# A change to a kernel

A Trainium2 kernel in raw Bass. Each change is traced through the code before it is run; then its result is given, and at the end why.

## The inputs

From the reference program:

~~~python
D_MODEL = 2048
BATCH = 1
SEQ = 256
DEPTH = 1
HEAD_DIM = 128
N_HEADS = D_MODEL // HEAD_DIM
N_FOX_HEADS = N_HEADS // 2
N_NSA_HEADS = N_HEADS - N_FOX_HEADS
NSA_GROUP = 4
NSA_KV_HEADS = N_NSA_HEADS // NSA_GROUP
D_MIX = (N_FOX_HEADS + N_NSA_HEADS) * HEAD_DIM
CMP_BLOCK = 32
CMP_STRIDE = 16
SLC_BLOCK = 64
SLC_TOPK = 16
WINDOW = 512
Q_BLOCK = 128
D_FF = -(-8 * D_MODEL // (3 * 256)) * 256
RMS_EPS = 1e-6
NEG_INF = -1e30
FORCE_SCORE = 1e9
FOX_W = N_FOX_HEADS * HEAD_DIM
NSA_W = N_NSA_HEADS * HEAD_DIM
KV_W = NSA_KV_HEADS * HEAD_DIM
IN_SPLITS = (FOX_W, FOX_W, FOX_W, N_FOX_HEADS, NSA_W, KV_W, KV_W, KV_W, KV_W, KV_W, KV_W, 3 * N_NSA_HEADS)
IN_WIDTH = sum(IN_SPLITS)
N_ATTN_HEADS = 8
ATTN_WIDTH = N_ATTN_HEADS * HEAD_DIM
N_CONV_GROUPS = 8
CONV_CH = N_CONV_GROUPS * HEAD_DIM
MIX_WIDTH = ATTN_WIDTH + CONV_CH
IN_COLS = 3 * ATTN_WIDTH + 2 * CONV_CH
CONV_K = 31
MOBA_BLOCK = 256
MOBA_TOPK = 3
Q_CHUNK = 128
N_MOD = 6
LN_EPS = 1e-5
NEG_INF_2 = -1e30
def setup_inputs(seed=0):
    out = dict(first_inputs(seed))
    for name, value in second_inputs(seed + 1).items():
        if name != "x":
            out[name + "_2"] = value
    return out
def setup_inputs(seed=0):
    import zlib
    import numpy as np
    out = dict(_drawn_inputs(seed))
    spreads = {}
    factors = {'attn_norm': 4.545,
     'fox_q_norm': 8.0,
     'fox_k_norm': 8.0,
     'nsa_q_norm': 8.0,
     'cmp_k_norm': 8.0,
     'slc_k_norm': 8.0,
     'win_k_norm': 8.0,
     'cmp_pos_k': 28.553,
     'cmp_pos_v': 7.786,
     'ffn_norm': 3.858,
     'mix_pre_g_2': 8.0,
     'mix_post_g_2': 181.127,
     'conv_b_2': 57.04,
     'conv_ln_g_2': 171.843,
     'conv_ln_b_2': 179.377,
     'ffn_pre_g_2': 182.105,
     'ffn_post_g_2': 200.0}
    for name, (base, spread) in spreads.items():
        noise = np.random.default_rng([zlib.crc32(name.encode()), seed]).standard_normal(out[name].shape)
        drawn = base * np.exp(spread * noise) if base else spread * noise
        out[name] = __import__('jax').numpy.asarray(drawn.astype(out[name].dtype))
    for name, factor in factors.items():
        out[name] = (out[name] * factor).astype(out[name].dtype)
    return out
~~~

## The kernel

This version passes the check below. Parts that the changes do not touch are left out, as marked.

~~~python
def build_two_blocks(nc, io, out):
    import concourse.bass as bass
    from concourse import mybir
    from contextlib import ExitStack
    import itertools
    F32, F32R = mybir.dt.float32, mybir.dt.float32r
    ACT = mybir.ActivationFunctionType
    ALU = mybir.AluOpType
    AX = mybir.AxisListType
    P = 128
    T, D = io["x"].shape[1], io["x"].shape[2]
    TT = T // P
# ... lines 13 to 18 left out
    CW = 512
# ... lines 20 to 38 left out
    def chunk(w, n0, st, prev=None, k0=0, nu=NU, n_step=0, ada=None, **more):
        c = dict(w=w, n0=n0, n_step=n_step, st=st, prev=prev, k0=k0, nu=nu, C=pos["C"], U=pos["U"],
                 R=pos["R"], ada=None, keep=pending.pop() if pending else None, **more)
        if ada is not None and ada["half"] == 1:
            pending.append(dict(kind=ada["kind"], dst=ada["dst"], row=ada["row"]))
# ... lines 44 to 61 left out
    prev = None
# ... lines 63 to 65 left out
        prev = cons
# ... lines 67 to 80 left out
    def ada_pair(kind, col, dst, step=0, n=1):
# ... lines 82 to 86 left out
        return [dict(kind=kind, col=col, dst=dst, blk=b, row=i, half=h, step=step) for h in range(2)]
    def out_pairs(w, dst, prev, ada, first):
        got = []
        for p in range(2):
            a = ada[p] or [None, None]
            for h in range(2):
                n = 2 * p + h
                got.append(chunk(w, n * CW, "mid", prev, ada=a[h], first=first if n == 0 else None))
                prev = ("add", dst, n, *(("sum", 1) if dst == "x" else ("gated_copy", 3)))
        return got, prev
    S_OUT1, prev = out_pairs("w_out", "x", None,
                             [ada_pair("row", 4 * CW * 2, 0), ada_pair("row", 4 * CW * 2 + CW, CW)], "mix1")
    LAST_OUT1 = prev
    def ffn(tag, dst, ada_list, f, prev=None):
# ... lines 101 to 105 left out
        for g, n in enumerate(groups):
            def pair(j, trips, prev):
# ... lines 108 to 110 left out
                elif al:
                    blocks = [al.pop(0) for _ in range(min(trips, len(al)))]
# ... lines 113 to 121 left out
                if trips > 1:
                    for k, m in (("C", 2), ("U", 2 * NU), ("R", 2 * NU)):
                        pos[k] += m * (trips - 1)
                    if a[0]:
                        pos["A"] += 8 * (trips - 1)
                        pending[0]["row"] += trips - 1
                        pending[0]["dst"] += (trips - 1) * (4 if a[0]["kind"] == "col" else CW)
# ... lines 129 to 134 left out
            while j < n:
# ... lines 136 to 139 left out
                if trips > 1:
                    body, _ = pair(j, trips, nxt)
                    steps.append(dict(loop=trips, body=body))
                else:
                    body, _ = pair(j, 1, nxt)
# ... lines 145 to 149 left out
            for p in range(2):
# ... lines 151 to 154 left out
                for h in range(2):
# ... lines 156 to 158 left out
                    how = ("copy" if dst == "y" and g == 0 else "part", None)
                    if g == len(groups) - 1:
                        how = ("sum", 2) if dst == "x" else ("gated_sum", 5)
                    prev = ("add", dst, m, *how)
# ... lines 163 to 166 left out
    S_FFN1, LAST_FFN1 = ffn("", "x", col_blocks, 0, LAST_OUT1)
# ... lines 168 to 170 left out
    MOD_AT = next(c for c in S_FFN1 if "loop" not in c and c["ada"] and c["ada"]["row"] >= N_MOD)
# ... lines 172 to 176 left out
    prev = None
# ... lines 178 to 204 left out
        prev = cons
# ... lines 206 to 218 left out
    LAST_C = {"in1": C_IN1, "out1": S_OUT1[-1]["C"] + 1, "ffn1": S_FFN1[-1]["C"] + 1,
              "in2": S_IN2[-1]["C"] + 1, "out2": S_OUT2[-1]["C"] + 1, "ffn2": S_FFN2[-1]["C"] + 1}
    LAST_U = {"ffn1": S_FFN1[-1]["U"] + S_FFN1[-1]["nu"], "ffn2": S_FFN2[-1]["U"] + S_FFN2[-1]["nu"], "in1": U_IN1, "out2": S_OUT2[-1]["U"] + NU, "in2": S_IN2[-1]["U"] + NU}
    TAIL = S_FFN2[-1]
    assert TAIL["ada"] is None and TAIL["first"] is None
    BY_TILE = {S_FFN1[-1]["C"]: 1, S_OUT2[-1]["C"]: 2, TAIL["C"]: 3}
    HEADS = {S_IN1[0]["C"]: 0, S_IN2[0]["C"]: 2 * NU, S_FFN2[0]["C"]: 3 * NU}
    EARLY_HEAD = 3
    SQUARES = [(0, 0, q) for q in range(D // CW)]
# ... lines 228 to 230 left out
    SQ_AT = {key: n + 1 for n, key in enumerate(SQUARES)}
    TURNS = [c for _, c in IN1 if c[0] != "value"] + [c for _, c in IN2 if c[0] not in ("value", "keep_a")]
    NORMED = [c for _, c in IN1 if c[0] in ("normed", "kv")]
    consumer_of = {}
    def note(steps, last):
        for s in steps:
            for trip in range(s.get("loop", 1)):
                for c in s.get("body", [s]):
                    p = c["prev"]
                    C = c["C"] + 2 * trip
# ... lines 241 to 245 left out
    note(S_FFN1, LAST_FFN1)
# ... lines 247 to 250 left out
    for C in range(len(consumer_of)):
# ... lines 252 to 270 left out
    with top:
# ... lines 272 to 280 left out
        x_res = sb("x_res", [P, TT, D])
# ... lines 282 to 405 left out
        y_acc = sb("y_acc", [P, TT, D], F32, Ds)
        gate_row2 = sb("gate_row2", [P, D], F32, Ds)
# ... lines 408 to 427 left out
        ss_act, ms_ready, std_ready, rstd_ready = (sem("ss_act"), sem("ms_ready"), sem("std_ready"),
# ... lines 429 to 431 left out
        y_gated, small_folded = sem("y_gated"), sem("small_folded")
# ... lines 433 to 473 left out
        def wait_read(eng, C, r=None):
            key, value = READ[C]
            eng.wait_ge(READ_SEM[key], at(value, r, 2))
# ... lines 477 to 495 left out
        def keep(eng, prev, t, put, done):
# ... lines 497 to 504 left out
            elif kind == "plain" and prev[1] == "kcvc":
                put(heads["kc"][:, :, cols_t], v(0, 2), 1.0)
                put(heads["vc"][:, :, cols_t], v(2, 4), 1.0).then_inc(done, 1)
            elif kind == "plain":
# ... lines 509 to 531 left out
        def _(sp):
            sp.dma_start(rows0[0:KD, :], ROWS0[0][0]).then_inc(gain_loaded, 16)
            for i, (n0, n1) in enumerate(zip(X_CUTS, X_CUTS[1:])):
                for t in range(TT):
                    sp.dma_start(x_res[:, t, n0:n1],
# ... lines 537 to 544 left out
            def load_params(i):
                for dst, src in params[3 * i:3 * i + 3]:
                    sp.dma_start(dst, src).then_inc(params_loaded, 16)
# ... lines 548 to 567 left out
            def load(c, r):
                for u in range(c["nu"]):
# ... lines 570 to 579 left out
                    ada_at = ADA_LATE if c is S_OUT2[0] else ADA_FIRST if c is S_FFN1[0] else ADA_AT
# ... lines 581 to 615 left out
            run(S_FFN1, sp, load)
# ... lines 617 to 620 left out
            sp.dma_start(gate_row2[:, :], io["ffn_post_g_2"][0].partition_broadcast(P)).then_inc(gate_loaded, 16)
            run(S_FFN2, sp, load)
            for h in range(2):
                sp.wait_ge(x_out, h + 1)
                sp.dma_start(out[0, 0:P, h * D // 2:(h + 1) * D // 2],
                             x_res[:, 0, h * D // 2:(h + 1) * D // 2]).then_inc(out_stored, 16)
            for n, (c0, c1) in enumerate(((0, 1024), (1024, 1536), (1536, D))):
                sp.wait_ge(x_out, 3 + n)
                sp.dma_start(out[0, P:T, c0:c1], x_res[:, 1, c0:c1]).then_inc(out_stored, 16)
            sp.wait_ge(out_stored, 16 * 5)
        @block.gpsimd
        def _(pool):
# ... lines 633 to 730 left out
        def _(pe):
# ... lines 732 to 743 left out
            def turn_x(i):
# ... lines 745 to 752 left out
                for c in range(KPU):
                    k = KPU * j + c
                    for t in range(TT):
                        ins = pe.transpose(TURN[i % 2][:, (c * TT + t) * P:(c * TT + t + 1) * P],
                                           x_res[:, t, k * P:(k + 1) * P], ident[:, :])
# ... lines 758 to 765 left out
            def in1_gemm(c, r):
                if c is S_IN1[1]:
                    gemm(c, r, after=lambda u: turn_params() if u == 2 else None)
                elif c is S_IN1[3]:
                    gemm(c, r, after=small_gemm)
                elif c is S_IN1[SMALL_OUT + 2]:
                    gemm(c, r, after=lambda u: cum_gemm() if u == 6 else None)
                elif c is S_IN1[-2]:
                    gemm(c, r, after=key_blocks)
                elif c is S_IN1[-1]:
# ... lines 776 to 783 left out
            def turn_raw(n, u):
# ... lines 785 to 791 left out
                for c in range(KPU):
                    k = KPU * u + c
                    for t in range(TT):
                        ins = pe.transpose(TURN[i % 2][:, (c * TT + t) * P:(c * TT + t + 1) * P],
                                           x_res[:, t, k * P:(k + 1) * P], ident[:, :])
                ins.then_inc(xn_turned, 1)
            def first_gemm(c, n):
                if n == 2:
                    wait_read(pe, S_FFN1[-1]["C"])
# ... lines 801 to 803 left out
                for u in range(2):
                    for c_, t in itertools.product(range(KPU), range(TT)):
                        k = KPU * u + c_
                        ins = pe.matmul(TURN[u][:, (c_ * TT + t) * P:(c_ * TT + t + 1) * P],
                                        x_res[:, t, k * P:(k + 1) * P], ysb[:, 1, t * P:(t + 1) * P], start=True,
# ... lines 809 to 874 left out
            def products(c, r, u, tiles):
                hi, lo = (act_hi, act_lo) if c["st"] == "act" else (mid_hi, mid_lo)
                A_, nu, U = acc(c["C"]), c["nu"], c["U"] + u
                s = U % SPLIT_SLOTS
                n = HEADS.get(c["C"])
                def part(a, w, stop=False):
                    for kk in range(KPU):
                        k = KPU * u + kk
                        for t in tiles:
                            ins = pe.matmul(A_[t][:, :], a[:, k, t * P:(t + 1) * P], w[:, s, kk, :],
# ... lines 885 to 894 left out
                for kk in range(KPU):
                    k = KPU * u + kk
                    for t in tiles:
                        h_, l_ = hi[:, k, t * P:(t + 1) * P], lo[:, k, t * P:(t + 1) * P]
                        pe.matmul(A_[t][:, :], h_, w_hi[:, s, kk, :], start=(k == 0), stop=False)
                        pe.matmul(A_[t][:, :], l_, w_hi[:, s, kk, :], start=False, stop=False)
                pe.wait_ge(lo_done, at(U + 1, r, 2 * nu))
                return part(hi, w_lo, stop=True)
            def gemm(c, r, before=lambda u: None, after=lambda u: None, units=None):
                C, nu = c["C"], c["nu"]
                by_tile = {TAIL["C"]: SPLIT_SLOTS}.get(C, 1) if C in BY_TILE else 0
                for u in units or range(nu):
# ... lines 907 to 922 left out
                    elif u == nu - by_tile:
# ... lines 924 to 950 left out
            def first_scores(j0):
                C = (C_IN1 if j0 == 0 else LAST_C["in2"])
# ... lines 953 to 992 left out
            def compress(c):
# ... lines 994 to 998 left out
                for j in range(c["nu"]):
                    U = c["U"] + j
# ... lines 1001 to 1061 left out
            gemm(S_FFN1[0], None, lambda u: pe.wait_ge(act_lo_done, NU + u + 1),
                 lambda u: turn_x(NU + u + 4) if u in (2, 3) else None)
            run(S_FFN1[1:], pe, gemm)
# ... lines 1065 to 1086 left out
        def _(act):
# ... lines 1088 to 1092 left out
            def square(i, t, q, src):
                act.activation(ysb[:, 0, :], src, ACT.Square, accum_out=sq_sum[:, i, t, q:q + 1]).then_inc(ss_act, 1)
                act.wait_ge(ss_act, SQ_AT[i, t, q])
# ... lines 1096 to 1101 left out
            def last_square(prev, C, t):
                _, dst, q, how, i = prev
                if how == "gated_copy":
# ... lines 1105 to 1108 left out
                    square(i, t, q, acc(C - 1)[t][:, :])
                else:
                    if t == 0:
                        act.wait_ge(last_added, 1 if dst == "x" else 2)
                    else:
                        wait_read(act, C - 1)
                    d = x_res if dst == "x" else y_acc
                    square(i, t, q, d[:, t, q * CW:(q + 1) * CW])
# ... lines 1117 to 1148 left out
            def in1_split(c, r):
                def before(u):
                    if c is S_IN1[0] and u > 0:
                        tile_hi(u)
                def after(u):
                    if c is S_IN1[0] and u == 0:
                        tile_hi(u)
                    if c is S_IN1[0] and u == 6:
                        load_small(0)
                    if c is S_IN1[1] and u == 5:
                        load_small(1)
                    if c is S_IN1[0] and u in (5, 7) or c is S_IN1[1] and u in (0, 1):
                        q = {5: 0, 7: 1, 0: 2, 1: 3}[u]
                        act.wait_ge(x_loaded[q + 1], 32)
                        square(0, 0, q, x_res[:, 0, q * CW:(q + 1) * CW])
                    if c is S_IN1[1] and u == 2:
                        root(0)
                        act.wait_ge(rstd_ready, 1)
                    if c is S_IN1[2] and u == 2:
                        act.wait_ge(small_loaded, 32)
                        act.activation(ws[:, :, 0, :], w_small[:, :, :], ACT.Copy).then_inc(ws_split_hi, 1)
                    if c is S_IN1[1] and u == 7:
                        act.wait_ge(cols_ready, 3)
                    if c is S_IN1[7] and 1 <= u < 5:
                        kind, ab = (u - 1) % 2, (u - 1) // 2
                        act.wait_ge(blk_add, u)
                        act.activation(blocks[kind][:, CMP_STRIDE * ab:CMP_STRIDE * (ab + 1), 0, :, :].rearrange(
                                           "p l g n -> p l (g n)"),
                                       full_of(kind).rearrange("p (l m) -> p l m", l=CMP_STRIDE), ACT.Copy).then_inc(
                            blk_hi, 1)
                    if c is S_IN1[-2] and u == 4:
                        act.wait_ge(kc_summed, 1)
                        link(act.activation(kcn[:, :], MISC[1][0:64, 2 * HD:3 * HD], ACT.Square, accum_out=kc_ss[:, 0:1]))
                        act.activation(kc_ss[:, 1:2], kc_ss[:, 0:1], ACT.Sqrt, bias=consts[0:64, 0:1],
                                       scale=1.0 / HD).then_inc(kc_std, 1)
                split(c, r, before, after=after)
            def out1_split(c, r):
                split(c, r, after=lambda u: tile_hi(NU + u - 4) if c is S_OUT1[3] and u >= 4 else None)
            def ffn1_split(c):
                def after(u):
                    if u < 2:
                        tile_hi(NU + u + 4)
                    if u >= 6:
                        tile_hi(NU + u)
                    if u == 5:
                        root(1)
                        act.wait_ge(rstd_ready, 2)
                split(c, None, after=after)
            def pre(prev, C, r):
                if prev is None:
                    return
                A_, free = acc(C - 1), acc_free[(C - 1) % 2]
                kind = prev[0]
                if kind == "gate":
                    q = prev[1]
                    if q >= 1:
                        act.wait_ge(h_ready, at(2 * q, r, 2))
# ... lines 1206 to 1220 stand in the diff
                                             A_[t][:, :], ACT.Copy, scale=rstd[:, 0, t:t + 1] if prev[1] == "fv" else 1.0)
                        if t == TT - 1:
                            ins.then_inc(free, 1)
                elif kind == "keep_a":
                    if prev[1] >= 1:
                        act.wait_ge(glu_ready, 2 * prev[1])
                    for t in range(TT):
                        ins = act.activation(a_keep[:, t, :], A_[t][:, :], ACT.Copy)
                        if t == TT - 1:
                            ins.then_inc(free, 1)
                elif kind == "glu":
                    for t in range(TT):
                        act.activation(zsb[:, t, :], A_[t][:, :], ACT.Sigmoid).then_inc(glu_sig, 1)
                elif kind == "plain":
                    i = TURNS.index(prev)
                    if i >= 1:
                        act.wait_ge(turned, i)
                    for t in range(TT):
                        ins = act.activation(ysb[:, t, :], A_[t][:, :], ACT.Copy,
                                             scale=rstd[:, 0, t:t + 1] if prev[1] == "kcvc" else 1.0)
                        if t == TT - 1:
                            ins.then_inc(free, 1)
                elif kind in ("normed", "kv"):
                    k = HPC if kind == "normed" else NSA_G
                    m = NORMED.index(prev)
                    for t in range(TT):
                        if kind == "kv":
                            act.activation(vals["vs" if prev[1] == "ks" else "vw"][:, t, :, :].rearrange(
                                "p h d -> p (h d)"), A_[t][:, NSA_G * HD:], ACT.Copy, scale=rstd[:, 0, t:t + 1])
                        for h in range(k):
                            link(act.activation(zsb[:, t, h * HD:(h + 1) * HD], A_[t][:, h * HD:(h + 1) * HD],
                                                ACT.Square, scale=rstd[:, 0, t:t + 1],
                                                accum_out=head_ss[:, t * HPC + h:t * HPC + h + 1]))
                    if m >= 1:
# ... lines 1255 to 1260 stand in the diff
                if prev[0] == "up":
                    q = prev[1]
                    k0 = at(prev[2], r, 4)
                    for t in range(TT):
                        act.wait_ge(h_turned, at(2 * q + t + 1, r, 2))
                        act.activation(mid_hi[:, bass.ds(k0, 4), t * P:(t + 1) * P],
                                       TURN[t][:, :].rearrange("p (k t) -> p k t", t=P), ACT.Copy).then_inc(
                            mid_hi_done, 1)
                    return
                i = TURNS.index(prev)
                act.wait_ge(turned, i + 1)
                keep(act, prev, 0, lambda o, s, g: act.activation(o, s, ACT.Copy, scale=g), turn_out_a)
            def product(n):
                k, g = PRODUCTS[n]
                if n == 0 or g // 4 != PRODUCTS[n - 1][1] // 4:
                    act.wait_ge(turn_out_a, TURNS.index(("glu", g // 4)) + 1)
                    act.wait_ge(turn_out_d, TURNS.index(("glu", g // 4)) + 1)
                if n >= N_TMP:
                    act.wait_ge(conv_pool, adds_through(n - N_TMP))
                act.activation(conv_tmp[:, n % N_TMP, :], uT[:, g, k:k + T], ACT.Copy,
                               scale=conv_w_cols[:, g, k:k + 1]).then_inc(conv_prod, 1)
            def split(c, r, before=lambda u: None, units=None, after=lambda u: None):
                prods = list(c.get("products", []))
                for u in units or range(c["nu"]):
                    before(u)
                    R, U = c["R"] + u, c["U"] + u
                    act.wait_ge(raw_loaded[R % RAW_SLOTS], at(16 * (R // RAW_SLOTS + 1), r, 16 * 2 * c["nu"] // 4))
                    if U >= SPLIT_SLOTS:
                        act.wait_ge(parts_used, at(U - SPLIT_SLOTS + 1, r, 2 * c["nu"]))
                    act.activation(w_hi[:, U % SPLIT_SLOTS].rearrange("p k n -> p (k n)"),
                                   raw[:, R % RAW_SLOTS].rearrange("p k n -> p (k n)"), ACT.Copy).then_inc(hi_done, 1)
                    after(u)
                    for _ in range(-(-len(prods) // (c["nu"] - u))):
# ... lines 1294 to 1299 stand in the diff
                        for t in range(TT):
                            square(4, t, q, y_acc[:, t, q * CW:(q + 1) * CW])
                    if c is S_IN1[SMALL_OUT] and u == 6:
                        act.wait_ge(cols_ready, 2)
                        act.activation(c_act[:, :], cols[:, 64:64 + KD], ACT.Silu).then_inc(c_ready, 1)
                    if c is S_IN1[SMALL_OUT + 1] and u == 6:
                        act.wait_ge(lf_d, 1)
                        link(act.activation(lf[:, 2], lf[:, 1], ACT.Exp, scale=-1.0))
                        act.activation(lf[:, 3], lf[:, 2], ACT.Ln, bias=consts[:, 2:3]).then_inc(lf_a, 1)
                        act.activation(gate_e[:, :, :], small[:, :, FOX_H:], ACT.Exp, scale=-1.0).then_inc(gate_exp, 1)
                if u == c["nu"] - 1:
                    post(c["prev"], c["C"], r)
            def early_split(c, i, j1):
                if j1 - 3 <= i < j1 - 3 + EARLY:
                    split(c, None, units=[i - (j1 - 3)])
            def attend(j0, j1, probT, row_min, row_sum, hook=lambda i: None):
                for i in range(j0, j1 + 3):
                    if i < j1:
                        for t, c0, n in ((0, 0, P), (1, P, T)):
                            act.wait_ge(reduced, 2 * i + t + 1)
                            if i - j0 >= 2:
                                act.wait_ge(p_turned, i - 1)
                            act.activation(prob_of(i)[:, c0:c0 + n], cost_of(i)[:, c0:c0 + n], ACT.Exp,
                                           bias=row_min[:, i % 2, t:t + 1], scale=-1.0,
                                           accum_out=row_sum[:, i % 2, t:t + 1]).then_inc(exped, 1)
                    if j0 + 2 <= i < j1 + 2:
                        j = i - 2
                        act.wait_ge(p_turned, j + 1)
                        if j - j0 >= 2:
                            act.wait_ge(pv_done, j - 1)
                        act.activation(probT[:, j % 2, :], bank[j % 2][:, 0:TAB], ACT.Copy).then_inc(p_out, 1)
                    if i >= j0 + 3 and JOBS[i - 3]["last"]:
                        b = JOBS[i - 3]
                        act.wait_ge(pv_done, i - 2)
                        act.activation(mid_hi[:, b["chunk"], :], bank[4 + b["o"] % 2][:, 0:T], ACT.Copy).then_inc(
                            o_hi, 1)
                    hook(i)
            act.wait_ge(tables_made, 1)
            root_table()
            act.wait_ge(gain_ready, 1)
            run_in1(act, in1_split, lambda c: split(c, None))
            act.wait_ge(cmp_shift, 1)
            act.activation(cmp_prob[:, :, :], cmp_cost[:, :, :], ACT.Exp, scale=-1.0).then_inc(cmp_exp, 1)
            def compressed(i):
                if i == 1:
                    act.wait_ge(parts_used, LAST_U["in1"])
                    pre(LAST1, C_IN1, None)
                if i == 4:
                    act.wait_ge(cmp_pT, 1)
                    act.activation(cmp_probT[:, :, :].rearrange("p h t -> p (h t)"), MISC[0][:, :],
                                   ACT.Copy).then_inc(cmp_pT_out, 1)
                early_split(S_OUT1[0], i, N_JOB1)
            attend(0, N_JOB1, probT1, row_min1, row_sum1, compressed)
            split(S_OUT1[0], None, units=range(EARLY, NU))
            run(S_OUT1[1:], act, out1_split)
            ffn1_split(S_FFN1[0])
            run(S_FFN1[1:], act, split)
# ... lines 1357 to 1398 left out
            for t in range(TT):
# ... lines 1400 to 1403 left out
                square(4, t, 3, y_acc[:, t, D - CW:D])
# ... lines 1405 to 1414 left out
        def _(dve):
# ... lines 1416 to 1420 left out
            def dot(t, q):
                cols_q = slice(q * CW, (q + 1) * CW)
                dve.tensor_tensor_reduce(zsb[:, 0, :], y_acc[:, t, cols_q], x_res[:, t, cols_q], 1.0, 0.0, ALU.mult,
                                         ALU.add, x_dot_y[:, t, q:q + 1]).then_inc(dot_done, 1)
                dve.wait_ge(dot_done, TT * q + t + 1)
            def mean_root(i):
                dve.wait_ge(ss_act, SQ_AT[i, 0 if i == 0 else TT - 1, D // CW - 1])
# ... lines 1428 to 1512 left out
            def whole(kind):
                dst, tmp = ((kcn, vcn), (vcn, kcn))[kind]
                dve.wait_ge(parts_used, CMP[kind]["U"] + 4)
                link(dve.tensor_copy(tmp[:, :], MISC[1 - kind][0:64, HD:2 * HD]))
                return dve.tensor_tensor(dst[:, :], MISC[1 - kind][0:64, 0:HD], tmp[:, :], ALU.add)
            def in1_split(c, r):
# ... lines 1519 to 1521 left out
                def after(u):
                    if c is S_IN1[0] and u == 0:
                        tile_lo(u)
                    if c is S_IN1[0] and u in (5, 7) or c is S_IN1[1] and u in (0, 1):
                        q = {5: 0, 7: 1, 0: 2, 1: 3}[u]
                        x_q = x_res[:, 1, q * CW:(q + 1) * CW]
# ... lines 1528 to 1581 left out
                        if u == 6:
                            link(dve.tensor_reduce(cmp_min[:, :], cmp_cost[:, :, :], AX.X, ALU.min))
                            dve.tensor_tensor(cmp_cost[:, :, :], cmp_cost[:, :, :],
                                              cmp_min[:, :].unsqueeze(2).to_broadcast([P, TT * NSA_H, 32]),
                                              ALU.subtract).then_inc(cmp_shift, 1)
                    if c is S_IN1[2] and u == 4:
                        dve.wait_ge(ws_split_hi, 1)
                        dve.tensor_tensor(ws[:, :, 1, :], w_small[:, :, :], ws[:, :, 0, :].bitcast(F32),
                                          ALU.subtract).then_inc(ws_split, 1)
                split(c, r, before, after)
            def out1_split(c, r):
                split(c, r, after=lambda u: tile_lo(NU + u - 4) if c is S_OUT1[3] and u >= 4 else None)
            def ffn1_split(c):
                def after(u):
                    if u < 2:
                        tile_lo(NU + u + 4)
                    if u >= 6:
                        tile_lo(NU + u)
                    if u == 5:
                        mean_root(1)
                split(c, None, after=after)
            def pre(prev, C, r):
                if prev is None:
                    return
                A_, free = acc(C - 1), acc_free[(C - 1) % 2]
                kind = prev[0]
                if kind == "up":
                    q = prev[1]
                    dve.wait_ge(sig_ready, at(2 * q + 2, r, 2))
                    if q >= 1:
                        dve.wait_ge(h_turned, at(2 * q, r, 2))
                    for t in range(TT):
                        if q < FF // CW:
                            ins = dve.scalar_tensor_tensor(zsb[:, t, :], A_[t][:, :], rstd[:, 1, t:t + 1], ysb[:, t, :],
                                                           ALU.mult, ALU.mult)
                        else:
                            ins = dve.tensor_tensor(zsb[:, t, :], A_[t][:, :], ysb[:, t, :], ALU.mult)
                        ins.then_inc(h_ready, 1)
                    return
                if kind == "add":
                    _, dst, n, how, i = prev
                    d = x_res if dst == "x" else y_acc
                    cols_n = slice(n * CW, (n + 1) * CW)
                    for t in range(TT):
                        o = d[:, t, cols_n]
                        if how == "gated_copy":
                            dve.wait_ge(ss_act, SQ_AT[i, t, n])
                            ins = dve.tensor_tensor(o, A_[t][:, :], gate_row1[:, cols_n], ALU.mult)
                        elif how == "copy":
                            ins = dve.tensor_copy(o, A_[t][:, :])
                        else:
                            ins = dve.tensor_tensor(o, A_[t][:, :], o, ALU.add)
                        if t == TT - 1:
                            ins.then_inc(free, 1)
                    if how == "gated_copy":
# ... lines 1637 to 1647 stand in the diff
                    m, i = NORMED.index(prev), TURNS.index(prev)
                    dve.wait_ge(head_std_ready, m + 1)
                    dve.reciprocal(head_rstd[:, :], head_std[:, :]).then_inc(head_sq, 1)
                    dve.wait_ge(head_sq, m + 1)
                    per_head = head_rstd[:, :].rearrange("p (t h) -> p t h", t=TT)
                    link(dve.tensor_tensor(per_head, per_head, rstd[:, 0, :].unsqueeze(2).to_broadcast([P, TT, HPC]),
                                           ALU.mult))
                    if i >= 1:
                        dve.wait_ge(turned, i)
                    for t in range(TT):
                        ins = dve.tensor_tensor(
                            ysb[:, t, 0:k * HD].rearrange("p (h d) -> p h d", d=HD),
                            A_[t][:, 0:k * HD].rearrange("p (h d) -> p h d", d=HD),
                            head_rstd[:, t * HPC:t * HPC + k].unsqueeze(2).to_broadcast([P, k, HD]), ALU.mult)
                        if t == TT - 1:
                            ins.then_inc(free, 1)
                elif kind == "glu":
                    i = TURNS.index(prev)
                    dve.wait_ge(turned, i)
# ... lines 1667 to 1672 stand in the diff
                if prev[0] == "up":
                    q = prev[1]
                    k0 = at(prev[2], r, 4)
                    for t in range(TT):
                        dve.wait_ge(mid_hi_done, at(2 * q + t + 1, r, 2))
                        dve.tensor_tensor(mid_lo[:, bass.ds(k0, 4), t * P:(t + 1) * P],
                                          TURN[t][:, :].rearrange("p (k t) -> p k t", t=P),
                                          mid_hi[:, bass.ds(k0, 4), t * P:(t + 1) * P].bitcast(F32),
                                          ALU.subtract).then_inc(mid_lo_done, 1)
                    return
                dve.wait_ge(turned, TURNS.index(prev) + 1)
                keep(dve, prev, 1, lambda o, s, g: dve.tensor_scalar(o, s, g, None, ALU.mult), turn_out_d)
            conv_n, conv_at = [0], {}
            def conv_step(k, g):
                if k == 0:
                    dve.wait_ge(turn_out_a, TURNS.index(("glu", g // 4)) + 1)
                    dve.wait_ge(turn_out_d, TURNS.index(("glu", g // 4)) + 1)
                else:
                    dve.wait_ge(conv_dve, conv_at[g])
                conv_at[g] = conv_n[0] + 1
                src, wk = uT[:, g, k:k + T], conv_w_cols[:, g, k:k + 1]
                i = CONV_DVE.index(g)
                part = MISC[i // 2][:, (i % 2) * T:(i % 2 + 1) * T] if i < 4 else convT[:, g, :]
                if k == 0:
                    ins = dve.tensor_scalar(part, src, wk, cols[:, 86 + g:87 + g], ALU.mult, ALU.add)
                else:
                    o = part if k < CONV_K - 1 else convT[:, g, :]
                    ins = dve.scalar_tensor_tensor(o, src, wk, part, ALU.mult, ALU.add)
                ins.then_inc(conv_dve, 1)
                conv_n[0] += 1
            def ada_step(c, r, i):
                a = c["ada"]
                unit = a["A"] + i
                dve.wait_ge(ada_loaded[unit % 2], at(16 * (unit // 2 + 1), r, 64))
                for kk in range(KPU):
                    k = a["half"] * 8 + 2 * i + kk
                    w = ada_raw[:, unit % 2, kk, :]
                    cc = c_act[:, k:k + 1]
                    if k == 0:
                        if a["kind"] == "col":
                            dve.wait_ge(ada_summed, 2)
                        elif a["row"] >= 1:
                            dve.wait_ge(ada_summed, at(a["row"], r, 1))
                        dve.wait_ge(ada_bias_loaded, at(16 * (a["blk"] + 1), r, 16))
                        ins = dve.scalar_tensor_tensor(ada_acc[:, :], w, cc, ada_bias[:, :], ALU.mult, ALU.add)
                    else:
                        dve.wait_ge(ada_used, at(2 * unit + kk, r, 16))
                        ins = dve.scalar_tensor_tensor(ada_acc[:, :], w, cc, ada_acc[:, :], ALU.mult, ALU.add)
                    ins.then_inc(ada_used, 1)
                if a["kind"] == "col" and a["half"] == 1 and i == 3:
                    dve.wait_ge(ada_used, at(2 * unit + 2, r, 16))
                    dve.transpose(ada_t[:, :], ada_acc[:, :]).then_inc(ada_turned, 1)
                    dve.wait_ge(ada_turned, at(a["row"] + 1, r, 1))
                    w_cols = CW // 32
                    dve.tensor_reduce(col_part[:, bass.ds(at(w_cols * a["row"], r, w_cols), w_cols)],
                                      ada_t[:, :].rearrange("p (b i) -> p b i", i=32), AX.X, ALU.add).then_inc(
                        ada_cols, 1)
            def ada_keep(a, r):
# ... lines 1731 to 1733 left out
                row = gate_row1 if a["kind"] == "row" else gate_row2
                o = row[:, bass.ds(at(a["dst"], r, CW), CW)]
# ... lines 1736 to 1747 left out
            def split(c, r, before=lambda u: None, after=lambda u: None, units=None):
                nu = c["nu"]
                conv = list(c.get("conv", []))
                for u in units or range(nu):
                    before(u)
                    R, U = c["R"] + u, c["U"] + u
                    dve.wait_ge(hi_done, at(U + 1, r, 2 * nu))
                    if U >= SPLIT_SLOTS:
                        dve.wait_ge(parts_used, at(U - SPLIT_SLOTS + 1, r, 2 * nu))
                    dve.tensor_tensor(w_lo[:, U % SPLIT_SLOTS].rearrange("p k n -> p (k n)"),
                                      raw[:, R % RAW_SLOTS].rearrange("p k n -> p (k n)"),
                                      w_hi[:, U % SPLIT_SLOTS].bitcast(F32).rearrange("p k n -> p (k n)"),
                                      ALU.subtract).then_inc(lo_done, 1)
                    after(u)
                    for _ in range(-(-len(conv) // (nu - u))):
                        conv_step(*conv.pop(0))
                    ada_at = ADA_AT
                    if c is S_OUT1[0] or c is S_OUT2[0]:
                        ada_at = ADA_LATE
                    if c is S_FFN1[0]:
                        ada_at = ADA_FIRST
                    if c["ada"] and u in ada_at:
                        ada_step(c, r, ada_at.index(u))
                    if u == 2 and c is S_OUT1[2]:
                        dve.wait_ge(gate_loaded, 16)
                    if u == 7 and (c is MOD_AT or c is S_IN2[1]):
                        mods(0 if c is MOD_AT else 1)
                    if u == 2 and c["keep"]:
                        ada_keep(c["keep"], r)
                    if c is S_IN1[SMALL_OUT + 1] and u == 3:
                        dve.wait_ge(small_mm, 2)
                        dve.tensor_tensor(small[:, :, :], MISC[0][:, 0:TT * N_SMALL].rearrange("p (t n) -> p t n", t=TT),
                                          rstd[:, 0, :].unsqueeze(2).to_broadcast([P, TT, N_SMALL]),
                                          ALU.mult).then_inc(small_out, 1)
                    if u == 3:
                        pre(c["prev"], c["C"], r)
                    if c is S_IN1[SMALL_OUT] and u == 3:
                        dve.wait_ge(small_mm, 1)
                        dve.tensor_copy(ysb[0:2 * N_SMALL, 0, 0:T], MISC[0][0:2 * N_SMALL, 0:T]).then_inc(
                            small_folded, 1)
                    if c is S_IN1[SMALL_OUT + 1] and u == 3:
                        dve.wait_ge(small_out, 1)
                        link(dve.tensor_tensor(lf[:, 0], small[:, :, 0:FOX_H],
                                               forget_bias[:, :].unsqueeze(1).to_broadcast([P, TT, FOX_H]), ALU.add))
                        dve.scalar_tensor_tensor(lf[:, 1], lf[:, 0], -1.0, lf[:, 0], ALU.mult, ALU.max).then_inc(lf_d, 1)
                        link(dve.tensor_scalar(lf[:, 4], lf[:, 0], 0.0, None, ALU.min))
                    if c is S_IN1[SMALL_OUT + 3] and u == 1:
                        dve.wait_ge(cum_summed, 1)
                        dve.tensor_copy(cumT[:, :, :].rearrange("p g t -> p (g t)"), MISC[0][:, :]).then_inc(
                            cum_copied, 1)
                    if c is S_IN1[SMALL_OUT + 2] and u == 1:
                        dve.wait_ge(lf_a, 1)
                        dve.tensor_tensor(lf[:, 5], lf[:, 3], lf[:, 4], ALU.subtract).then_inc(lf_d, 1)
                        dve.wait_ge(lf_d, 2)
                        dve.wait_ge(spread_zero, 1)
                        dve.tensor_copy(spread[:, :, :, :, 0], lf[:, 5].rearrange("p t (g a) -> p t g a", a=4)).then_inc(
                            spread_made, 1)
# ... lines 1805 to 1810 stand in the diff
                    ada_step(c, r, 3)
                post(c["prev"], c["C"], r)
            def early_split(c, i, j1):
                if j1 - 2 <= i < j1 - 2 + EARLY:
                    split(c, None, units=[i - (j1 - 2)])
            def attend(j0, j1, row_min, row_sum, row_inv, hook=lambda i: None):
                for i in range(j0, j1 + 4):
                    if i < j1:
                        b = JOBS[i]
                        tab = {"mask2": lambda: mask2[:, :], "alibi": lambda: alibi[:, b["h"], :],
                               "mask": lambda: None}[b["table"]]()
                        if b["decay"]:
                            dve.wait_ge(decay_made, b["h"] + 1)
                        dve.wait_ge(scored, i + 1)
                        if i - j0 >= 2:
                            dve.wait_ge(exped, 2 * (i - 1))
                        for t, c0, n in ((0, 0, P), (1, P, T)):
                            dve.tensor_tensor_reduce(cost_of(i)[:, c0:c0 + n], bank[2 + i % 2][:, c0:c0 + n],
                                                     (tab[:, T - n:T] if not b["decay"] else
                                                      near[:, b["h"], :] if t == 0 else tabs[:, b["h"], :]),
                                                     1.0, 3.0e38, ALU.add, ALU.min,
                                                     row_min[:, i % 2, t:t + 1]).then_inc(reduced, 1)
                    if j0 < i <= j1:
                        j = i - 1
                        b = JOBS[j]
                        dve.wait_ge(exped, 2 * j + 2)
                        link(dve.reciprocal(row_inv[:, j % 2, :], row_sum[:, j % 2, :]))
                        if b["gate"] is not None:
                            link(dve.tensor_tensor(row_inv[:, j % 2, :], row_inv[:, j % 2, :],
                                                   gates[:, :, b["gate"]], ALU.mult))
                        for t, c0, n in ((0, 0, P), (1, P, T)):
                            dve.tensor_scalar(prob_of(j)[:, c0:c0 + n], prob_of(j)[:, c0:c0 + n],
                                              row_inv[:, j % 2, t:t + 1], None, ALU.mult).then_inc(scaled, 1)
                    if i >= j0 + 4 and JOBS[i - 4]["last"]:
                        b = JOBS[i - 4]
                        dve.wait_ge(o_hi, b["o"] + 1)
                        dve.tensor_tensor(mid_lo[:, b["chunk"], :], bank[4 + b["o"] % 2][:, 0:T],
                                          mid_hi[:, b["chunk"], :].bitcast(F32), ALU.subtract).then_inc(o_lo, 1)
                    hook(i)
            def last_add(prev, C, t):
                _, dst, q, how, i = prev
                A_, free = acc(C - 1), acc_free[(C - 1) % 2]
                if t == 0:
                    dve.wait_ge(half_done, BY_TILE[C - 1])
                else:
                    dve.wait_ge(parts_used, LAST_U["out2" if how == "gated_copy" else "ffn1" if dst == "x" else "ffn2"])
                if how == "gated_copy":
                    dve.wait_ge(ss_act, SQ_AT[i, t, q])
                d = x_res if dst == "x" else y_acc
                o = d[:, t, q * CW:(q + 1) * CW]
                if how == "gated_copy":
                    ins = dve.tensor_tensor(o, A_[t][:, :], gate_row1[:, q * CW:(q + 1) * CW], ALU.mult)
                else:
                    ins = dve.tensor_tensor(o, A_[t][:, :], o, ALU.add)
                if t == 1:
                    ins.then_inc(free, 1)
                    wait_read(dve, C - 1)
                elif how == "gated_copy":
                    ins.then_inc(y_copied, 1)
                    dve.wait_ge(y_copied, 1)
                else:
                    ins.then_inc(last_added, 1)
                    dve.wait_ge(last_added, 1 if dst == "x" else 2)
            def gated_add(q):
                for t in range(TT):
                    cols_q = slice(q * CW, (q + 1) * CW)
                    dve.scalar_tensor_tensor(x_res[:, t, cols_q], y_acc[:, t, cols_q], rstd[:, 3, t:t + 1],
                                             x_res[:, t, cols_q], ALU.mult, ALU.add).then_inc(x_new, 1)
            def gated_out(t, c0, c1):
                dve.scalar_tensor_tensor(x_res[:, t, c0:c1], y_acc[:, t, c0:c1], rstd[:, 5, t:t + 1],
                                         x_res[:, t, c0:c1], ALU.mult, ALU.add).then_inc(x_out, 1)
# ... lines 1882 to 1915 left out
            ffn1_split(S_FFN1[0])
            run(S_FFN1[1:], dve, split)
# ... lines 1918 to 1958 left out
            dve.wait_ge(ss_act, SQ_AT[3, 1, 3])
# ... lines 1960 to 1971 left out
            dve.wait_ge(ss_act, SQ_AT[4, 1, 3])
# ... lines 1973 to 1984 left out
            for t in range(TT):
                last_add(LAST_FFN2, LAST_C["ffn2"], t)
                dve.wait_ge(ss_act, SQ_AT[5, t, 3])
                dve.tensor_tensor(y_acc[:, t, q3], y_acc[:, t, q3], gate_row2[:, q3], ALU.mult).then_inc(y_gated, 1)
# ... lines 1989 to 1992 left out
                dve.wait_ge(y_gated, TT * (D // CW) - 1 + t)
# ... lines 1994 to 2021 left out
~~~

## The check

Each version is built for the chip and then run in the instruction-level simulator with its race detector on. The run must end, and the outputs must be finite and agree with the reference within bounds. A version can fail by a data race, a semaphore race, a deadlock, NaN or inf, wrong values, a read of memory that it has not written, or a refusal by the build. The simulator fills memory that was never written with NaN and refuses most reads of bytes that still belong to an earlier tile.

## Change 1, to the kernel above

~~~diff
--- before.py
+++ after.py
@@ -1206,15 +1206,9 @@
                     for t in range(TT):
                         g = rstd[:, 1, t:t + 1] if q < FF // CW else 1.0
                         act.activation(ysb[:, t, :], A_[t][:, :], ACT.Silu, scale=g).then_inc(sig_ready, 1)
-                elif kind == "add" and prev[4] is not None:
-                    _, dst, n, how, i = prev
+                elif kind == "add" and prev[3] == "gated_copy":
                     for t in range(TT):
-                        if how == "gated_copy":
-                            square(i, t, n, A_[t][:, :])
-                        else:
-                            wait_read(act, C - 1)
-                            d = x_res if dst == "x" else y_acc
-                            square(i, t, n, d[:, t, n * CW:(n + 1) * CW])
+                        square(prev[4], t, prev[2], A_[t][:, :])
                 elif kind == "value":
                     for t in range(TT):
                         ins = act.activation(vals[prev[1]][:, t, prev[2]:prev[2] + HPC, :].rearrange("p h d -> p (h d)"),
@@ -1255,6 +1249,14 @@
                         act.wait_ge(head_sq, m)
                     act.activation(head_std[:, :], head_ss[:, :], ACT.Sqrt, bias=consts[:, 0:1],
                                    scale=1.0 / HD).then_inc(head_std_ready, 1)
+            def finished_squares(prev, C):
+                if prev is None or prev[0] != "add" or prev[4] is None or prev[3] == "gated_copy":
+                    return
+                _, dst, n, _, i = prev
+                wait_read(act, C - 1)
+                for t in range(TT):
+                    d = x_res if dst == "x" else y_acc
+                    square(i, t, n, d[:, t, n * CW:(n + 1) * CW])
             def post(prev, C, r):
                 if prev is None or prev[0] in ("value", "keep_a", "add", "gate"):
                     return
@@ -1294,6 +1296,8 @@
                         product(prods.pop(0))
                     if u == 3:
                         pre(c["prev"], c["C"], r)
+                    if u == (3 if c is S_FFN1[0] else 5):
+                        finished_squares(c["prev"], c["C"])
                     if u == 5 and c in S_OUT2[1:]:
                         wait_read(act, c["C"] - 1)
                         q = c["prev"][2]
@@ -1637,11 +1641,6 @@
                         wait_read(dve, C - 1)
                         for t in range(TT):
                             dot(t, n)
-                    if how == "gated_sum":
-                        for t in range(TT):
-                            dve.wait_ge(ss_act, SQ_AT[i, t, n])
-                            o = d[:, t, cols_n]
-                            dve.tensor_tensor(o, o, gate_row2[:, cols_n], ALU.mult).then_inc(y_gated, 1)
                     return
                 if kind in ("normed", "kv"):
                     k = HPC if kind == "normed" else NSA_G
@@ -1667,6 +1666,12 @@
                     for t in range(TT):
                         dve.wait_ge(glu_sig, 2 * prev[1] + t + 1)
                         dve.tensor_tensor(ysb[:, t, :], zsb[:, t, :], a_keep[:, t, :], ALU.mult).then_inc(glu_ready, 1)
+            def gate_sum(prev):
+                _, dst, n, how, i = prev
+                for t in range(TT):
+                    dve.wait_ge(ss_act, SQ_AT[i, t, n])
+                    o = y_acc[:, t, n * CW:(n + 1) * CW]
+                    dve.tensor_tensor(o, o, gate_row2[:, n * CW:(n + 1) * CW], ALU.mult).then_inc(y_gated, 1)
             def post(prev, C, r):
                 if prev is None or prev[0] in ("value", "keep_a", "add", "gate"):
                     return
@@ -1805,6 +1810,8 @@
                         dve.wait_ge(gate_exp, 1)
                         link(dve.tensor_scalar(gate_e[:, :, :], gate_e[:, :, :], 1.0, None, ALU.add))
                         dve.reciprocal(gates[:, :, :], gate_e[:, :, :]).then_inc(gates_ready, 1)
+                    if u == 5 and c["prev"] and c["prev"][0] == "add" and c["prev"][3] == "gated_sum":
+                        gate_sum(c["prev"])
                 if u < nu - 1:
                     return
                 if c["ada"] and nu < 7:
~~~

### Trace

1. The hunks, in order.
- ACT `pre`: the `add` branch keeps only `gated_copy`, squaring PSUM `A_[t]` into `ysb[:, 0, :]`, with `sq_sum` and `ss_act`.
- ACT `finished_squares` (new): one `wait_read(act, C - 1)`, then squares of `x_res` or `y_acc` columns.
- ACT `split`: calls it at u = 5, or at u = 3 for `S_FFN1[0]`.
- DVE `pre`: the `gated_sum` loop on `y_acc`, `gate_row2` and `y_gated` is removed.
- DVE `gate_sum` (new): the same loop, with `y_acc` named directly.
- DVE `split`: calls it at u = 5.

2. Tuple layout. `prev = ("add", dst, n, *how)` has five fields: `prev[1]` dst, `prev[2]` column group, `prev[3]` how, `prev[4]` square index or None. The new `square(prev[4], t, prev[2], A_[t])` equals the old `square(i, t, n, ...)`. `copy` and `part` carry None and return early. The only remaining kinds with an index are `sum` with 1 or 2 and `gated_sum` with 5. All indices match.

3. Does every moved square have a unit 5? `out1` chunks use the default nu = `NU`; D/P = 16 k-tiles at two per unit (`ada_step` uses 2*i + kk) gives NU = 8. For the FFN, D_FF = 22*256 = 5632, so FF/CW = 11 column chunks. `mid_hi` takes 4 k-tiles per chunk and is indexed by 16 k-tiles in the projections, suggesting groups of at most 4 chunks. A last group of 3 has 12 k-tiles, hence nu = 6 and units 0..5. The definition of `groups` is left out. The printed `if c["ada"] and nu < 7: ada_step(c, r, 3)` recovers only the fourth ada step, so it agrees with nu = 6. Unit 5 then exists and is the last one. At nu = 6 `u < nu - 1` is tested after the loop, so `gate_sum` is issued first. No square is lost on the printed evidence.

4. Order of `ss_act`. `square` increments and then waits `SQ_AT[i, t, q]`, so program order on ACT must follow the list. For i = 1: q = 0, 1, 2 in `S_OUT1[1..3]` at u = 5, then q = 3 in `S_FFN1[0]` at u = 3. For i = 2: q = 0, 1, 2 in the last group's chunks, then `last_square` for q = 3. For i = 5 likewise. Could a square of another index slip between u = 3 and u = 5? In `S_OUT2[1:]`, i = 3 comes at u = 3 through `pre` and i = 4 at u = 5; `finished_squares` returns there because the kind is `gated_copy`. No other square sits in those chunks. The t loop stays inside q. The sequence is unchanged.

5. Why unit 3 for `S_FFN1[0]`: `after(5)` runs `root(1)` on ACT and `mean_root(1)` on DVE, and `after(u)` comes before the new call in the loop. `mean_root(1)` waits `SQ_AT[1, 1, 3]`. Had the square been at u = 5, ACT would wait `rstd_ready >= 2` before issuing it. With u = 3, both squares are issued two units earlier. The exception closes this cycle.

6. The read of the finished sum. DVE at u = 3 adds into `x_res` or `y_acc`, and t = 1 carries `ins.then_inc(free, 1)`. ACT at u = 5 does `wait_read(act, C - 1)`, once instead of per t; nothing between the two squares writes those columns, so one wait covers both. The Trainium skill's VectorE page warns that same-engine order alone does not make data visible; here the reader is on another engine and waits a semaphore attached to the producing instruction of t = 1. ACT/DVE queues are strict FIFO, which covers t = 0, as it did before.

7. Who may overwrite the columns in the longer window? After `out1`, `x_res` column group n is next written by FFN1 down-projection adds, after DVE passed `mean_root(1)` on `ss_act`. After FFN1, the next writer is `gated_add`, long after the i = 2 squares were awaited for their root. Within `S_OUT1[2]`, DVE adds group 1 while ACT earlier squared group 0: disjoint columns. For `y_acc`, `gate_sum` itself waits `SQ_AT[5, t, n]`. The window is guarded.

8. Scratch `ysb[:, 0, :]`. The earlier user in the FFN is ACT's Silu output, read by DVE in `up`. That `up` is consumed at u = 3 of down chunk 0; the first square comes in chunk 1, after the wait on DVE's add of chunk 1, which follows the `up` on the same queue. Moving later only widens this distance. After the square, ACT waits its own `ss_act` before going on. PE's printed read is `ysb[:, 1, ...]`, another half.

9. `gate_sum` in a middle trip, chunk 2, prev n = 1. DVE: add at u = 3, `lo_done` for u = 4 and 5, then wait `SQ_AT[5, 0, 1]`, multiply, wait for t = 1, multiply. ACT: `hi_done` for u = 5, wait on the free increment from DVE's u = 3, squares. Does ACT's u = 5 need anything DVE issues after `gate_sum`? Its waits are `raw_loaded` and `parts_used` for an older unit, which needs `lo_done` of units already issued. PE's next accumulator is freed by the u = 3 increment. No cycle.

10. Last trip, TAIL: prev n = 2, squares and `gate_sum` at u = 5, giving six `y_gated` increments for n = 0..2. Then `last_add` waits `half_done`, and the tail adds two more; the wait `TT * 4 - 1 + t` = 7, 8 still matches. The write-after-write on `y_acc` between DVE's add and the multiply passes through ACT: free, `wait_read`, square, `ss_act`. The removed block took no other wait with it. `gate_row2` is written at u = 2 by `ada_keep`, and its use moves later only.

11. Loops and early splits. Loop bodies pass r, and `finished_squares` ignores it, but it acts only on indexed adds, which occur in the last group's unlooped chunks and in `S_FFN1[0]`. `early_split` of `S_OUT1[0]` has prev None, which both calls test. Operands are SBUF fp32 in forms used before.

12. Weighing: the riskiest new access is the ACT read of `y_acc` at u = 5 beside the DVE multiply of the same bytes, and `dve.wait_ge(ss_act, SQ_AT[i, t, n])` closes it. The remaining uncertainty is the left-out `groups`, which must give nu of at least 6. The forecast is that the version passes.

Verdict before the run: it passes the check (chance of passing: 91 in 100).

### Result

The version passed the check.

## Why change 1 passed

A near version deadlocked:

~~~text
DeadlockException: Deadlock detected!
simulate(): machine quiescent with 8 timeline(s) still parked — deadlock:
  Core 0: DVE waits for ACT, ACT waits for DVE.
  The program has branches, so an instruction said to be still to come may never run.
  Core 0: DVE is stuck at I-17873 (TensorReduce, kernel.py:1432): ss_act (Sem124) is 10 and must be >= 12. ACT I-14226 (Activation, kernel.py:1094) would add 1, but comes 2 instructions after I-14223, where ACT is stuck; 33 more instructions would add to it.
[cut]
~~~

From that version to this one:

~~~diff
--- before.py
+++ after.py
@@ -1297,5 +1297,5 @@
                     if u == 3:
                         pre(c["prev"], c["C"], r)
-                    if u == 5:
+                    if u == (3 if c is S_FFN1[0] else 5):
                         finished_squares(c["prev"], c["C"])
                     if u == 5 and c in S_OUT2[1:]:
~~~

The easiest place to break is `S_FFN1[0]`. Its previous add has index 1 and q = 3, the last squares that `mean_root(1)` needs. On ACT, `split` calls `after(u)` before the new call. At u == 5, `ffn1_split` runs `root(1)` and `act.wait_ge(rstd_ready, 2)`, while DVE runs `mean_root(1)`, which waits `SQ_AT[1, 1, 3]`. With `if u == 5:`, the two squares would stand behind ACT's wait for the root they feed.

The near version shows this. `SQUARES` starts with four entries for index 0, and six of index 1 (q = 0..2, two t) make the reported 10. The required 12 is `SQ_AT[1, 1, 3]`. The missing increment at I-14226 comes after I-14223, where ACT is stuck. I-14223 is likely a wait of `root(1)` or the `rstd_ready` wait; the print does not name it, and `root` is left out.

`if u == (3 if c is S_FFN1[0] else 5):` issues both squares two units before that wait. The deciding rule comes from the code: an in-order ACT stream must not wait for a result that needs its own later increment.

Elsewhere the order of `ss_act` is unchanged, `wait_read(act, C - 1)` guards each moved read of a finished sum, and `dve.wait_ge(ss_act, SQ_AT[i, t, n])` keeps `gate_sum` behind ACT's read.

On a chip. No chip run of this version is shown, and a pass in the simulator leaves that open.

The trace in hindsight. The forecast was right. Step 5 decided it: it names `mean_root(1)`, `root(1)`, the order of `after(u)` before the new call, and the wait `rstd_ready >= 2`. The near version's 10 against 12 confirms that cycle. One statement in step 11 is false: indexed adds also occur as the previous add of `S_OUT1[1..3]`, as step 4 itself says, and not only in the last group's chunks and `S_FFN1[0]`. The slip does not touch the forecast, because `out_pairs` makes those chunks one by one and not as loop bodies. Step 3 rested on the left-out `groups` and on the unprinted `ADA_AT` for nu = 6. Step 6 relied on the left-out table behind `wait_read`. Step 10's recount holds: six `y_gated` increments, then two, against waits of 7 and 8. The pass settles in the simulator that the last group's chunks reach unit 5, since otherwise later `ss_act` waits would lack their squares, and that the moved reads raise no reported race.

To carry over. When an increment is moved to a later unit of a shared loop, check for each special first or last chunk whether a hook on the same engine, called earlier in that unit, waits for something that needs this increment.
